# A change to a kernel

A Trainium2 kernel in Tile for eight cores. Each change is traced through the code before it is run; then its result is given, and at the end why.

## The inputs

From the reference program:

~~~python
D_MODEL = 1024
BATCH = 1
SEQ = 1024
DEPTH = 1
ATT_GROUPS = ((128, 1), (512, 4), (2048, 16))
ATT_HEADS_PER_GROUP = 4
ATT_HEADS = ATT_HEADS_PER_GROUP * len(ATT_GROUPS)
ATT_HEAD_DIM = 128
ATT_BLOCK = 128
ATT_W = ATT_HEADS * ATT_HEAD_DIM
ATT_OUT_W = ATT_HEADS_PER_GROUP * ATT_HEAD_DIM
RET_HEADS = 4
RET_QK_DIM = D_MODEL // RET_HEADS
RET_V_DIM = 2 * D_MODEL // RET_HEADS
RET_QK_W = RET_HEADS * RET_QK_DIM
RET_V_W = RET_HEADS * RET_V_DIM
RET_CHUNK = 128
D_FF = 4 * D_MODEL
IN_SPLITS = (ATT_W, ATT_W, ATT_W, RET_QK_W, RET_QK_W, RET_V_W, RET_V_W, D_MODEL, D_MODEL)
IN_W = sum(IN_SPLITS)
EPS = 1e-6
kernel_name = 'hybrid_dilated_attention_retention_block'
_drawn_inputs = setup_float32
def setup_float32(seed: int = 0) -> dict:
    key = jax.random.key(0)
    ks = jax.random.split(key, 14)
    def nrm(k, shape, scale):
        return scale * jax.random.normal(k, shape, jnp.float32)
    return {
        'x': nrm(ks[0], (BATCH, SEQ, D_MODEL), 1.0),
        'norm1_g': 1.0 + nrm(ks[1], (DEPTH, D_MODEL), 0.02),
        'w_in': nrm(ks[2], (DEPTH, D_MODEL, IN_W), D_MODEL ** -0.5),
        'q_norm_g': 1.0 + nrm(ks[3], (DEPTH, ATT_HEADS, ATT_HEAD_DIM), 0.02),
        'k_norm_g': 1.0 + nrm(ks[4], (DEPTH, ATT_HEADS, ATT_HEAD_DIM), 0.02),
        'ret_gn_g': 1.0 + nrm(ks[5], (DEPTH, RET_V_W), 0.02),
        'ret_gn_b': nrm(ks[6], (DEPTH, RET_V_W), 0.02),
        'w_proj_a': nrm(ks[7], (DEPTH, ATT_OUT_W, D_MODEL), ATT_OUT_W ** -0.5),
        'w_proj_b': nrm(ks[8], (DEPTH, RET_V_W, D_MODEL), RET_V_W ** -0.5),
        'w_out': nrm(ks[9], (DEPTH, D_MODEL, D_MODEL), D_MODEL ** -0.5),
        'norm2_g': 1.0 + nrm(ks[10], (DEPTH, D_MODEL), 0.02),
        'w_up': nrm(ks[11], (DEPTH, D_MODEL, D_FF), D_MODEL ** -0.5),
        'w_down': nrm(ks[12], (DEPTH, D_FF, D_MODEL), D_FF ** -0.5),
    }
def setup_float32(seed=0):
    import zlib
    import numpy as np
    out = dict(_drawn_inputs(seed))
    spreads = {}
    factors = {'norm1_g': 3.518,
     'q_norm_g': 8.0,
     'k_norm_g': 8.0,
     'ret_gn_g': 8.0,
     'ret_gn_b': 8.0,
     'norm2_g': 11.417}
    for name, (base, spread) in spreads.items():
        noise = np.random.default_rng([zlib.crc32(name.encode()), seed]).standard_normal(out[name].shape)
        drawn = base * np.exp(spread * noise) if base else spread * noise
        out[name] = jnp.asarray(drawn.astype(out[name].dtype))
    for name, factor in factors.items():
        out[name] = (out[name] * factor).astype(out[name].dtype)
    return out
def setup_inputs():
    return {k: jnp.asarray(v).astype(jnp.bfloat16) for k, v in setup_float32(0).items()}
~~~

## The kernel

This version passes the check below.

~~~python
import numpy as np
import ml_dtypes
import concourse.bass as bass
from concourse import mybir
BF = mybir.dt.bfloat16
F32 = mybir.dt.float32
ALU = mybir.AluOpType
ACT = mybir.ActivationFunctionType
EPS = 1e-6
P = 128
NEG = -1.0e30
MANUAL = {mybir.EngineType.PE}
LNEXP = "natural_log_exp_and_others"
GROUPS = [list(range(8))]
def input_shard_spec():
    return {}
def _att_bias():
    i = np.arange(128)[:, None].astype(np.float64)
    j = np.arange(128)[None, :].astype(np.float64)
    out = np.zeros((4, 128, 3, 256), np.float32)
    for p in range(4):
        for g, dil in enumerate((1, 4, 16)):
            slope = 2.0 ** (-8.0 * (g * 4 + p + 1) / 12.0)
            for kb in range(2):
                d = i - j + (128 if kb == 0 else 0)
                if g < 2:
                    ok = (d >= 0) & (d <= 128)
                    b = -slope * d * dil
                else:
                    ok = (d >= 0) & (d % 4 == 0)
                    b = -slope * d * 4
                out[p, :, g, kb * 128:(kb + 1) * 128] = np.where(ok, b, NEG)
    return out.reshape(4, 128, 768)
def _ret_table():
    b = np.arange(128)[:, None].astype(np.float64)
    c = np.arange(1024)[None, :].astype(np.float64)
    out = np.zeros((4, 128, 1024), np.float64)
    for p in range(4):
        lg = np.log(1.0 - 2.0 ** (-5.0 - p))
        d = c - b
        out[p] = np.where(d >= 0, np.exp(lg * np.maximum(d, 0.0)), 0.0) / 16.0
    return out.astype(ml_dtypes.bfloat16)
def _consts():
    eye = np.eye(128, dtype=np.float32)
    E = np.zeros((128, 4, 224), np.float32)
    for r in range(4):
        for i in range(r, 128, 4):
            E[i, r, 96 + (i - r) // 4] = 1.0
    H = np.zeros((128, 516), np.float32)
    for l in range(128):
        H[l, 4 * l + 3] = 1.0
    return np.concatenate([eye, E.reshape(128, 896), H], axis=1).astype(ml_dtypes.bfloat16)
def kernel(tc, ins, outs):
    nc = tc.nc
    out = outs[0]
    x = ins["x"][0]
    w_in = ins["w_in"][0].rearrange("(k p) c -> p k c", p=P)
    wproja = ins["w_proj_a"][0].rearrange("(k p) c -> p k c", p=P)
    wprojb = ins["w_proj_b"][0].rearrange("(k p) c -> p k c", p=P)
    wout_d = ins["w_out"][0].rearrange("(k p) c -> p k c", p=P)
    wup_d = ins["w_up"][0].rearrange("(k p) c -> p k c", p=P)
    wdn_d = ins["w_down"][0].rearrange("(k p) c -> p k c", p=P)
    c_bias = nc.inline_tensor(_att_bias(), name="c_bias")
    c_ret = nc.inline_tensor(_ret_table(), name="c_ret")
    c_mat = nc.inline_tensor(_consts(), name="c_mat")
    pid = nc.partition_id()
    spid = nc.sync.partition_id()
    pair = nc.sync.snap(spid // 2, min_val=0, max_val=3)
    vec, act, pe, pool, sp = nc.vector, nc.scalar, nc.tensor, nc.gpsimd, nc.sync
    def bank(ps, tag, dtype=F32, name=None):
        n = 512 if dtype == F32 else 1024
        return ps.tile([P, n], dtype, tag=tag, name=name or tag)
    with tc.sbuf_pool(name="base", bufs=1, side="left") as base, \
            tc.sbuf_pool(name="wlate", bufs=1, side="left") as wl:
        ident = base.tile([P, 128], BF, name="ident")
        ones = base.tile([P, 128], BF, name="ones")
        sr = base.tile([P, 16, 512], BF, name="sr")
        send = sr[:, 0:8, :]
        recv = sr[:, 8:16, :]
        gat = sr[:].rearrange("p (r a) f -> p r (a f)", a=2)
        x_own = base.tile([P, 1024], BF, name="x_own")
        xT_own = base.tile([P, 8, 128], BF, name="xT_own")
        xg_own = base.tile([P, 8, 128], BF, name="xg_own")
        rB_own = base.tile([P, 128], F32, name="rB_own")
        prow = base.tile([8, 128], BF, name="prow")
        pcol = base.tile([P, 8], F32, name="pcol")
        gBT = base.tile([P, 8, 128], BF, name="gBT")
        g2T = base.tile([P, 8, 128], BF, name="g2T")
        xt = [recv[:, 2 * t:2 * t + 2, :].rearrange("p a b -> p (a b)") if t < 4
              else send[:, 2 * (t - 4):2 * (t - 4) + 2, :].rearrange("p a b -> p (a b)") for t in range(8)]
        act.dma_start(out=ident[:], in_=c_mat[:, 0:128])
        for t in range(4):
            (sp if t % 2 == 0 else act).dma_start(out=xt[t], in_=x[t * P:(t + 1) * P, :])
        def load_x1():
            for t in range(4, 8):
                sp.dma_start(out=xt[t], in_=x[t * P:(t + 1) * P, :])
        pool.dma_start(out=prow[0:8, :], in_=ins["norm1_g"][0].rearrange("(k p) -> k p", p=P))
        vec.memset(ones[:], 1.0)
        act.preload_act_table_set(LNEXP)
        wout = wl.tile([P, 8, 1024], BF, name="wout")
        XT = wl.tile([P, 16, 512], BF, name="XT")
        W3 = wl.tile([P, 24, 512], BF, name="W3")
        wup0 = wl.tile([P, 8, 512], BF, name="wup0")
        wup = [wup0[:], W3[:, 0:8, :], W3[:, 8:16, :], W3[:, 16:24, :], XT[:, 0:8, :], XT[:, 8:16, :]]
        xT = XT[:].rearrange("p (k a) b -> p k (a b)", a=2)
        def w3(a, b, k):
            return W3[:, a:b, :].rearrange("p a b -> p (a b)").rearrange("p (k c) -> p k c", k=k)
        def load_up(i):
            sp.dma_start(out=wup[i], in_=wup_d[:, :, i * 512:(i + 1) * 512])
        right = tc.sbuf_pool(name="wproj", bufs=1, side="right")
        wp = right.__enter__()
        wpa = wp.tile([P, 4, 1024], BF, name="wpa")
        wpb = wp.tile([P, 16, 1024], BF, name="wpb")
        wgb = wp.tile([P, 8, 1024], BF, name="wgb")
        def prefetch():
            sp.dma_start(out=wgb[:], in_=w_in[:, :, 11776:12800])
            sp.dma_start(out=wpa[:], in_=wproja)
            sp.dma_start(out=wpb[:, 0:8, :], in_=wprojb[:, 0:8, :])
            sp.dma_start(out=wpb[:, 8:16, :], in_=wprojb[:, 8:16, :])
            sp.dma_start(out=wout[:], in_=wout_d)
            load_up(0)
        lnexp_after, pre_silu = [], []
        def nosync(later, earlier):
            tc.add_manual_dep(later.ins, earlier.ins.name,
                              mybir.DependencyInfo(mybir.DependencyClass.NoSync, mybir.DependencyReason.DATA), reason="table order")
        def rsqrt(dst, src, bias=0.0):
            a = act.activation(out=dst, in_=src, func=ACT.Ln, bias=bias)
            e = act.activation(out=dst, in_=dst, func=ACT.Exp, scale=-0.5)
            pre_silu.append(e)
            for p_ in lnexp_after:
                nosync(a, p_)
        def x_prep(ps, tag, ss, t, junk):
            tp = bank(ps, tag, BF)
            for k in range(8):
                pe.transpose(tp[:, k * 128:(k + 1) * 128], xt[t][:, k * 128:(k + 1) * 128], ident[:])
            vec.tensor_tensor(out=xT[:, :, t * 128:(t + 1) * 128],
                              in0=tp[:].rearrange("p (k t) -> p k t", k=8), in1=gBT[:], op=ALU.mult)
            act.activation(out=junk, in_=xt[t], func=ACT.Square, accum_out=ss[:, t:t + 1])
        def drive(units, *steps):
            for u in units:
                u()
                for g in steps:
                    next(g, None)
        def drain(g):
            for _ in g:
                pass
        def g_prep(ps, tag):
            tp = bank(ps, tag, BF)
            pe.transpose(tp[:, 0:8], prow[0:8, :], ident[0:8, 0:8])
            vec.tensor_copy(out=pcol[:, 0:8], in_=tp[:, 0:8])
            vec.tensor_copy(out=gBT[:], in_=pcol[:, 0:8].unsqueeze(2).to_broadcast([P, 8, 128]))
        def own_prep(ar, ps, tag):
            tp0 = bank(ps, tag, BF)
            pe.transpose(tp0[:, 0:8], prow2[0:8, :], ident[0:8, 0:8])
            g2c = ar.tile([P, 8], F32, name="g2c")
            vec.tensor_copy(out=g2c[:], in_=tp0[:, 0:8])
            pool.tensor_copy(out=g2T[:], in_=g2c[:].unsqueeze(2).to_broadcast([P, 8, 128]))
            tp = bank(ps, tag, BF)
            for k in range(8):
                pe.transpose(tp[:, k * 128:(k + 1) * 128], x_own[:, k * 128:(k + 1) * 128], ident[:])
            vec.tensor_copy(out=xT_own[:].rearrange("p k t -> p (k t)"), in_=tp[:])
            pool.tensor_tensor(out=xg_own[:], in0=xT_own[:], in1=gBT[:], op=ALU.mult)
            so = ar.tile([P, 1], F32, name="so")
            act.activation(out=x_own[:], in_=x_own[:], func=ACT.Square, accum_out=so[:])
            mo = ar.tile([P, 1], F32, name="mo")
            vec.tensor_scalar(out=mo[:], in0=so[:], scalar1=1.0 / 1024, scalar2=EPS, op0=ALU.mult, op1=ALU.add)
            ro = ar.tile([P, 1], F32, name="ro")
            rsqrt(ro[:], mo[:])
            rb = ar.tile([P, 128], BF, name="rbo", bufs=1)
            vec.tensor_scalar(out=rb[:], in0=ones[:], scalar1=ro[:], scalar2=None, op0=ALU.mult)
            rp = bank(ps, tag)
            pe.matmul(rp[:, 0:128], lhsT=rb[:], rhs=ident[:], start=True, stop=True)
            vec.tensor_copy(out=rB_own[:], in_=rp[:, 0:128])
        prow2 = base.tile([8, 128], BF, name="prow2")
        qrow = base.tile([6, 128], BF, name="qrow")
        def common_loads():
            pool.dma_start(out=prow2[:], in_=ins["norm2_g"][0].rearrange("(k p) -> k p", p=P))
            sp.dma_start(out=x_own[:], in_=x[bass.ds(spid * P, P), :])
        def retention():
            with tc.sbuf_pool(name="ret", bufs=1, side="left") as ar, \
                    tc.sbuf_pool(name="rwork", bufs=2, side="left") as wk_, \
                    tc.psum_pool(name="rps", bufs=1) as ps:
                ss = ar.tile([P, 8], F32, name="ss")
                wq, wk, wv, wg = w3(0, 4, 8), w3(4, 8, 8), W3[:, 8:16, :], W3[:, 16:24, :]
                rt = ar.tile([P, 1024], BF, name="rt")
                gnG = ar.tile([P, 512], BF, name="gnG")
                gnB = ar.tile([P, 512], BF, name="gnB")
                sp.dma_start(out=wq, in_=w_in[:, :, bass.ds(pair * 256 + 4608, 256)])
                sp.dma_start(out=wk, in_=w_in[:, :, bass.ds(pair * 256 + 5632, 256)])
                sp.dma_start(out=wv, in_=w_in[:, :, bass.ds(pair * 512 + 6656, 512)])
                sp.dma_start(out=wg, in_=w_in[:, :, bass.ds(pair * 512 + 8704, 512)])
                load_x1()
                sp.dma_start(out=rt[:], in_=c_ret[bass.ds(pair, 1), :, :].rearrange("a p c -> (a p) c"))
                sp.dma_start(out=gnG[:], in_=ins["ret_gn_g"][0:1, bass.ds(pair * 512, 512)].to_broadcast([P, 512]))
                sp.dma_start(out=gnB[:], in_=ins["ret_gn_b"][0:1, bass.ds(pair * 512, 512)].to_broadcast([P, 512]))
                common_loads()
                prefetch()
                qT = ar.tile([P, 2, 1024], BF, name="qT")
                kT = ar.tile([P, 2, 1024], BF, name="kT")
                v = ar.tile([P, 8, 512], BF, name="v")
                sgt = ar.tile([P, 8, 512], BF, name="sgt")
                G2 = ar.tile([P, 8, 512], BF, name="G2")
                mse = ar.tile([P, 8], F32, name="mse")
                r2 = ar.tile([P, 8], F32, name="r2")
                r1 = ar.tile([P, 8], F32, name="r1")
                epsr = ar.tile([P, 8], F32, name="epsr")
                sT = [ar.tile([P, (8 - j) * 128], BF, name=f"sT{j}") for j in range(8)]
                class PS:
                    def tile(self, shape, dtype, tag=None, name=None):
                        return ps.tile(shape, dtype, tag=tag, name=name, bufs={"tp": 2, "mm": 4, "o": 2}[tag])
                psx = PS()
                sched = tc.manual_schedule(engines=MANUAL)
                sched.__enter__()
                g_prep(psx, "tp")
                def stats(h):
                    s = slice(4 * h, 4 * h + 4)
                    vec.tensor_scalar(out=mse[:, s], in0=ss[:, s], scalar1=1.0 / 1024, scalar2=EPS, op0=ALU.mult, op1=ALU.add)
                    vec.reciprocal(out=r2[:, s], in_=mse[:, s])
                    rsqrt(r1[:, s], mse[:, s])
                    vec.tensor_scalar(out=epsr[:, s], in0=mse[:, s], scalar1=EPS, scalar2=None, op0=ALU.mult)
                def proj_T(dst, w, h, d):
                    pt = bank(psx, "mm")
                    for k in range(8):
                        pe.matmul(pt[:], lhsT=w[:, k, d * 128:(d + 1) * 128], rhs=xT[:, k, h * 512:(h + 1) * 512],
                                  start=(k == 0), stop=(k == 7))
                    act.copy(out=dst[:, d, h * 512:(h + 1) * 512], in_=pt[:])
                def proj_v(t):
                    pt = bank(psx, "mm")
                    for k in range(8):
                        pe.matmul(pt[:], lhsT=xT[:, k, t * 128:(t + 1) * 128], rhs=wv[:, k, :],
                                  start=(k == 0), stop=(k == 7))
                    act.activation(out=v[:, t, :], in_=pt[:], func=ACT.Copy, scale=r2[:, t:t + 1])
                silus = []
                def proj_g(t):
                    pt = bank(psx, "mm")
                    for k in range(8):
                        pe.matmul(pt[:], lhsT=xT[:, k, t * 128:(t + 1) * 128], rhs=wg[:, k, :],
                                  start=(k == 0), stop=(k == 7))
                    sl = act.activation(out=sgt[:, t, :], in_=pt[:], func=ACT.Silu, scale=r1[:, t:t + 1])
                    silus.append(sl)
                    for p_ in pre_silu:
                        nosync(sl, p_)
                    pool.tensor_tensor(out=G2[:, t, :], in0=sgt[:, t, :], in1=gnB[:], op=ALU.mult)
                    pool.tensor_tensor(out=sgt[:, t, :], in0=sgt[:, t, :], in1=gnG[:], op=ALU.mult)
                def qk(h, j):
                    q0 = max(j, 4 * h) * 128
                    n = (h + 1) * 512 - q0
                    pt = bank(psx, "mm")
                    for d in range(2):
                        pe.matmul(pt[:, 0:n], lhsT=kT[:, d, j * 128:(j + 1) * 128], rhs=qT[:, d, q0:q0 + n],
                                  start=(d == 0), stop=(d == 1))
                    o = q0 - j * 128
                    vec.tensor_tensor(out=sT[j][:, o:o + n], in0=pt[:, 0:n], in1=rt[:, o:o + n], op=ALU.mult)
                def av(i):
                    o = bank(psx, "o")
                    for j in range(i + 1):
                        pe.matmul(o[:], lhsT=sT[j][:, (i - j) * 128:(i - j + 1) * 128], rhs=v[:, j, :],
                                  start=(j == 0), stop=(j == i))
                    st = wk_.tile([P, 6], F32, tag="st", name="st")
                    mv = wk_.tile([P, 2], F32, tag="mv", name="mv")
                    rs = wk_.tile([P, 1], F32, tag="rs", name="rs")
                    nm = wk_.tile([P, 1], F32, tag="nm", name="nm")
                    vec.bn_stats(out=st[:], in_=o[:])
                    vec.bn_aggr(out=mv[:], in_=st[:])
                    rsqrt(rs[:], mv[:, 1:2], epsr[:, i:i + 1])
                    vec.tensor_scalar(out=nm[:], in0=mv[:, 0:1], scalar1=rs[:], scalar2=-1.0, op0=ALU.mult, op1=ALU.mult)
                    nr = wk_.tile([P, 512], BF, tag="nr", name="nr")
                    act.activation(out=nr[:], in_=o[:], func=ACT.Identity, bias=nm[:], scale=rs[:])
                    t1 = wk_.tile([P, 512], BF, tag="t1", name="t1")
                    vec.tensor_tensor(out=t1[:], in0=nr[:], in1=sgt[:, i, :], op=ALU.mult)
                    t2 = wk_.tile([P, 512], BF, tag="t2", name="t2")
                    vec.tensor_tensor(out=t2[:], in0=t1[:], in1=G2[:, i, :], op=ALU.add)
                    def fin():
                        tp = bank(psx, "tp", BF)
                        for c in range(4):
                            pe.transpose(tp[:, c * 128:(c + 1) * 128], t2[:, c * 128:(c + 1) * 128], ident[:])
                        act.copy(out=send[:, i, :], in_=tp[:, 0:512])
                    return fin
                def avs(chunks):
                    f = None
                    for i in chunks:
                        n = av(i)
                        yield
                        if f:
                            f()
                        f = n
                    yield
                    f()
                def junk():
                    return wk_.tile([P, 1024], BF, tag="junk", name="junk")[:]
                def xp(t):
                    x_prep(psx, "tp", ss, t, junk())
                for t in range(4):
                    xp(t)
                drive([lambda d=d: proj_T(qT, wq, 0, d) for d in range(2)])
                stats(0)
                drive([lambda d=d: proj_T(kT, wk, 0, d) for d in range(2)] + [lambda t=t: proj_v(t) for t in range(4)])
                for t in range(4, 8):
                    xp(t)
                qk(0, 0)
                qk(0, 1)
                qk(0, 2)
                qk(0, 3)
                drive([lambda d=d: proj_T(qT, wq, 1, d) for d in range(2)])
                stats(1)
                own_prep(wk_, psx, "tp")
                drive([lambda t=t: proj_g(t) for t in range(8)])
                load_up(3)
                pre = act.preload_act_table_set(LNEXP)
                for si in silus:
                    nosync(pre, si)
                lnexp_after.append(pre)
                g = avs(range(4))
                drive([lambda d=d: proj_T(kT, wk, 1, d) for d in range(2)], g)
                load_up(1)
                def v_qk(t):
                    proj_v(t)
                    qk(1, 2 * t - 8)
                    qk(1, 2 * t - 7)
                drive([lambda t=t: v_qk(t) for t in range(4, 8)], g)
                drain(g)
                for i in (2, 4, 5):
                    load_up(i)
                drain(avs(range(4, 8)))
                lnexp_after.clear()
                sched.__exit__(None, None, None)
        def attention():
            with tc.sbuf_pool(name="att", bufs=1, side="left") as ar, \
                    tc.sbuf_pool(name="awork", bufs=2, side="left") as wk_, \
                    tc.psum_pool(name="aps", bufs=1) as ps:
                ss = ar.tile([P, 8], F32, name="ss")
                wqk = [w3(2 * n, 2 * n + 2, 8) for n in range(6)]
                wv = w3(12, 18, 8).rearrange("p k (g c) -> p k g c", g=3)
                wga = w3(18, 22, 8)
                bias = ar.tile([P, 3, 256], F32, name="bias")
                cm = ar.tile([P, 1412], BF, name="cm")
                for m, nm in ((0, "q_norm_g"), (1, "k_norm_g")):
                    sp.dma_start(out=qrow[3 * m:3 * m + 3, :],
                                 in_=ins[nm][0].rearrange("(g h) d -> g h d", h=4)[:, bass.ds(pair, 1), :].rearrange("g h d -> (g h) d"))
                for g in range(3):
                    for m in range(2):
                        sp.dma_start(out=wqk[2 * g + m], in_=w_in[:, :, bass.ds(pair * 128 + (m * 1536 + g * 512), 128)])
                load_x1()
                sp.dma_start(out=cm[:], in_=c_mat[:, 128:1540])
                for g in range(3):
                    sp.dma_start(out=wv[:, :, g, :], in_=w_in[:, :, bass.ds(pair * 128 + (3072 + g * 512), 128)])
                sp.dma_start(out=bias[:].rearrange("p g c -> p (g c)"), in_=c_bias[bass.ds(pair, 1), :, :].rearrange("a p c -> (a p) c"))
                sp.dma_start(out=wga, in_=w_in[:, :, bass.ds(pair * 256 + 10752, 256)])
                common_loads()
                prefetch()
                E = cm[:, 0:896].rearrange("p (r c) -> p r c", r=4)
                H = cm[:, 896:1412]
                qT = [ar.tile([P, 1024], BF, name=f"qT{g}") for g in range(3)]
                kT = [ar.tile([P, 1024], BF, name=f"kT{g}") for g in range(3)]
                va = ar.tile([P, 8, 128], BF, name="va")
                vb = ar.tile([P, 8, 256], BF, name="vb")
                mse = ar.tile([P, 8], F32, name="mse")
                r1 = ar.tile([P, 8], F32, name="r1")
                epsr = ar.tile([P, 8], F32, name="epsr")
                hilo = ar.tile([P, 8, 2], BF, name="hilo")
                rS = ar.tile([P, 8], F32, name="rS")
                eB = ar.tile([P, 1024], BF, name="eB")
                rB = ar.tile([P, 1024], F32, name="rB")
                gqk = ar.tile([P, 6], F32, name="gqk")
                class PS:
                    def tile(self, shape, dtype, tag=None, name=None):
                        return ps.tile(shape, dtype, tag=tag, name=name, bufs={"g": 3, "mm": 3, "o": 1, "den": 1}[tag])
                psx = PS()
                sched = tc.manual_schedule(engines=MANUAL)
                sched.__enter__()
                g_prep(psx, "g")
                def stats(h):
                    s = slice(4 * h, 4 * h + 4)
                    vec.tensor_scalar(out=mse[:, s], in0=ss[:, s], scalar1=1.0 / 1024, scalar2=EPS, op0=ALU.mult, op1=ALU.add)
                    rsqrt(r1[:, s], mse[:, s])
                    vec.tensor_scalar(out=epsr[:, s], in0=mse[:, s], scalar1=EPS, scalar2=None, op0=ALU.mult)
                    vec.tensor_copy(out=hilo[:, s, 0], in_=r1[:, s])
                    vec.tensor_tensor(out=hilo[:, s, 1], in0=r1[:, s], in1=hilo[:, s, 0], op=ALU.subtract)
                    for src, dst in ((epsr, eB), (r1, rB)):
                        dg = wk_.tile([P, 4, 128], BF, tag="pB", name="dg")
                        vec.tensor_tensor(out=dg[:], in0=ident[:].unsqueeze(1).to_broadcast([P, 4, 128]),
                                          in1=src[:, s].unsqueeze(2).to_broadcast([P, 4, 128]), op=ALU.mult)
                        pb = bank(psx, "g")
                        pe.matmul(pb[:], lhsT=ones[:], rhs=dg[:].rearrange("p a b -> p (a b)"), start=True, stop=True)
                        act.copy(out=dst[:, h * 512:(h + 1) * 512], in_=pb[:])
                def stats_s(h):
                    s = slice(4 * h, 4 * h + 4)
                    pr = bank(psx, "g")
                    for r in range(4):
                        for j in range(4):
                            pe.matmul(pr[:, 2 * r:2 * r + 2], lhsT=E[:, r, 96 - 32 * j:224 - 32 * j], rhs=hilo[:, 4 * h + j, :],
                                      start=(j == 0), stop=(j == 3))
                    vec.tensor_reduce(out=rS[:, s], in_=pr[:, 0:8].rearrange("p (r t) -> p r t", t=2),
                                      axis=mybir.AxisListType.X, op=ALU.add)
                fins = []
                def proj_qk(h, g, m):
                    hs = slice(h * 512, (h + 1) * 512)
                    w = wqk[2 * g + m]
                    dst = (qT, kT)[m][g]
                    pt = bank(psx, "mm")
                    for k in range(8):
                        pe.matmul(pt[:], lhsT=w[:, k, :], rhs=xT[:, k, hs], start=(k == 0), stop=(k == 7))
                    sq = wk_.tile([P, 512], BF, tag="sq", name="sq")
                    act.activation(out=sq[:], in_=pt[:], func=ACT.Square)
                    vec.tensor_tensor(out=sq[:], in0=sq[:], in1=eB[:, hs], op=ALU.add)
                    def fin():
                        sp_ = bank(psx, "g")
                        pe.matmul(sp_[:], lhsT=ones[:], rhs=sq[:], start=True, stop=True)
                        rr = wk_.tile([P, 512], F32, tag="f", name="rr", bufs=3)
                        act.activation(out=rr[:], in_=sp_[:], func=ACT.Ln, scale=1.0 / 128)
                        act.activation(out=rr[:], in_=rr[:], func=ACT.Exp, scale=-0.5)
                        vec.scalar_tensor_tensor(out=dst[:, hs], in0=pt[:], scalar=gqk[:, 3 * m + g:3 * m + g + 1], in1=rr[:],
                                                 op0=ALU.mult, op1=ALU.mult)
                    fins.append(fin)
                    if len(fins) > 1:
                        fins.pop(0)()
                def tok_s(ap, h, r):
                    return ap[:, h * 512:(h + 1) * 512].rearrange("p (l r) -> p l r", r=4)[:, :, r]
                def proj_va(t):
                    pt = bank(psx, "mm")
                    for k in range(8):
                        pe.matmul(pt[:, 0:128], lhsT=xT[:, k, t * 128:(t + 1) * 128], rhs=wv[:, k, 0, :],
                                  start=(k == 0), stop=(k == 7))
                    act.activation(out=va[:, t, :], in_=pt[:, 0:128], func=ACT.Copy, scale=r1[:, t:t + 1])
                def proj_vb(t):
                    pt = bank(psx, "mm")
                    for k in range(8):
                        pe.matmul(pt[:, 0:256], lhsT=tok_s(xT[:, k, :], t // 4, t % 4), rhs=wv[:, k, 1:3, :].rearrange("p a b -> p (a b)"),
                                  start=(k == 0), stop=(k == 7))
                    act.activation(out=vb[:, t, :], in_=pt[:, 0:256], func=ACT.Copy, scale=rS[:, t:t + 1])
                def soft(h):
                    mA = wk_.tile([P, 4], BF, tag="mA", name="mA")
                    mB = wk_.tile([P, 4], BF, tag="mB", name="mB")
                    sA, sB = [], []
                    for u in range(4):
                        c = 4 * h + u
                        nA = 128 if c == 0 else 256
                        k0 = 0 if c == 0 else (c - 1) * 128
                        pt = bank(psx, "g")
                        pe.matmul(pt[:, 0:nA], lhsT=qT[0][:, c * 128:(c + 1) * 128], rhs=kT[0][:, k0:k0 + nA], start=True, stop=True)
                        s = wk_.tile([P, 256], F32, tag=f"sA{u}", name="sA", bufs=1)
                        vec.tensor_tensor_reduce(out=s[:, 0:nA], in0=pt[:, 0:nA], in1=bias[:, 0, 256 - nA:256], scale=1.0, scalar=NEG,
                                                 op0=ALU.add, op1=ALU.max, accum_out=mA[:, u:u + 1])
                        sA.append((s, nA))
                        nB = 128 * (h + 1)
                        pt = bank(psx, "g")
                        for g in (1, 2):
                            if h == 0:
                                keys = tok_s(kT[g], 0, u)
                            else:
                                keys = kT[g][:].rearrange("p (l r) -> p l r", r=4)[:, :, u]
                            pe.matmul(pt[:, (g - 1) * nB:g * nB], lhsT=tok_s(qT[g], h, u), rhs=keys, start=True, stop=True)
                        s = wk_.tile([P, 512], F32, tag=f"sB{u}", name="sB", bufs=1)
                        vec.tensor_tensor_reduce(out=s[:, 0:2 * nB].rearrange("p (g n) -> p g n", g=2),
                                                 in0=pt[:, 0:2 * nB].rearrange("p (g n) -> p g n", g=2),
                                                 in1=bias[:, 1:3, 256 - nB:256], scale=1.0, scalar=NEG,
                                                 op0=ALU.add, op1=ALU.max, accum_out=mB[:, u:u + 1])
                        sB.append((s, nB))
                        yield
                    pm = bank(psx, "g")
                    for r in range(4):
                        for j in range(4):
                            pe.matmul(pm[:, r:r + 1], lhsT=E[:, r, 96 - 32 * j:224 - 32 * j], rhs=mA[:, j:j + 1],
                                      start=(j == 0), stop=(j == 3))
                    for j in range(4):
                        for r in range(4):
                            o = 3 - r + 128 * j
                            pe.matmul(pm[:, 4 + j:5 + j], lhsT=H[:, o:o + 128], rhs=mB[:, r:r + 1],
                                      start=(r == 0), stop=(r == 3))
                    nM = wk_.tile([P, 8], F32, tag="nM", name="nM")
                    vec.tensor_tensor(out=nM[:, 0:4], in0=pm[:, 0:4], in1=mB[:], op=ALU.max)
                    vec.tensor_tensor(out=nM[:, 4:8], in0=pm[:, 4:8], in1=mA[:], op=ALU.max)
                    nN = wk_.tile([P, 8], F32, tag="nN", name="nN")
                    vec.tensor_scalar(out=nN[:], in0=nM[:], scalar1=-1.0, scalar2=None, op0=ALU.mult)
                    yield
                    oT = bank(psx, "o")
                    dn = bank(psx, "den")
                    pts = []
                    for u in range(4):
                        s, nA = sA[u]
                        pA = wk_.tile([P, 256], BF, tag="pA", name="pA")
                        act.activation(out=pA[:, 0:nA], in_=s[:, 0:nA], func=ACT.Exp, bias=nN[:, 4 + u:5 + u])
                        s, nB = sB[u]
                        pB = wk_.tile([P, 512], BF, tag="pB", name="pB")
                        act.activation(out=pB[:, 0:2 * nB], in_=s[:, 0:2 * nB], func=ACT.Exp, bias=nN[:, u:u + 1])
                        tp = bank(psx, "g", BF)
                        n = 0
                        for b in range(nA // 128):
                            pe.transpose(tp[:, n * 128:(n + 1) * 128], pA[:, b * 128:(b + 1) * 128], ident[:])
                            n += 1
                        for b in range(2 * nB // 128):
                            pe.transpose(tp[:, n * 128:(n + 1) * 128], pB[:, b * 128:(b + 1) * 128], ident[:])
                            n += 1
                        pT = wk_.tile([P, 768], BF, tag=f"pT{u}", name="pT", bufs=1)
                        vec.tensor_copy(out=pT[:, 0:n * 128], in_=tp[:, 0:n * 128])
                        pts.append((pT, nA // 128, nB // 128))
                        yield
                    for u in range(4):
                        pT, a, _ = pts[u]
                        c = 4 * h + u
                        for b in range(a):
                            kb = c - (a - 1) + b
                            for dst, lhs in ((oT, va[:, kb, :]), (dn, ones[:])):
                                pe.matmul(dst[:, u * 128:(u + 1) * 128], lhsT=lhs, rhs=pT[:, b * 128:(b + 1) * 128],
                                          start=(u == 0 and b == 0), stop=False, skip_group_check=True)
                    yield
                    for u in range(4):
                        pT, a, nb = pts[u]
                        for g in range(2):
                            for b in range(nb):
                                n = a + g * nb + b
                                kt = 4 * b + u if h == 1 else u
                                last = g == 1 and b == nb - 1
                                for dst, lhs in ((oT, vb[:, kt, g * 128:(g + 1) * 128]), (dn, ones[:])):
                                    pe.matmul(dst[:].rearrange("p (l r) -> p l r", r=4)[:, :, u], lhsT=lhs,
                                              rhs=pT[:, n * 128:(n + 1) * 128], start=False, stop=last, skip_group_check=True)
                        yield
                    rc = wk_.tile([P, 512], F32, tag="f", name="rc", bufs=3)
                    act.activation(out=rc[:], in_=dn[:], func=ACT.Ln)
                    act.activation(out=rc[:], in_=rc[:], func=ACT.Exp, scale=-1.0)
                    vec.tensor_tensor(out=send[:, 4 * h:4 * h + 4, 0:128], in0=oT[:].rearrange("p (s t) -> p s t", s=4),
                                      in1=rc[:].rearrange("p (s t) -> p s t", s=4), op=ALU.mult)
                def gate_a(h, j):
                    hs = slice(h * 512, (h + 1) * 512)
                    if True:
                        pt = bank(psx, "mm")
                        for k in range(8):
                            pe.matmul(pt[:], lhsT=wga[:, k, j * 128:(j + 1) * 128], rhs=xT[:, k, hs], start=(k == 0), stop=(k == 7))
                        z = wk_.tile([P, 512], F32, tag="f", name="z", bufs=3)
                        vec.tensor_tensor(out=z[:], in0=pt[:], in1=rB[:, hs], op=ALU.mult)
                        vec.tensor_scalar(out=z[:], in0=z[:], scalar1=-80.0, scalar2=None, op0=ALU.max)
                        act.activation(out=z[:], in_=z[:], func=ACT.Exp, scale=-1.0)
                        act.activation(out=z[:], in_=z[:], func=ACT.Ln, bias=1.0)
                        act.activation(out=send[:, 4 * h:4 * h + 4, 128 + 128 * j:256 + 128 * j],
                                       in_=z[:].rearrange("p (s t) -> p s t", s=4), func=ACT.Exp, scale=-1.0)
                def gq_prep():
                    tp = bank(psx, "g", BF)
                    pe.transpose(tp[:, 0:6], qrow[0:6, :], ident[0:6, 0:6])
                    vec.tensor_scalar(out=gqk[:, 0:3], in0=tp[:, 0:3], scalar1=128.0 ** -0.5, scalar2=None, op0=ALU.mult)
                    vec.tensor_copy(out=gqk[:, 3:6], in_=tp[:, 3:6])
                def xp(t):
                    x_prep(psx, "g", ss, t, wk_.tile([P, 1024], BF, tag="f", name="junk", bufs=3)[:])
                for t in range(4):
                    xp(t)
                gq_prep()
                stats(0)
                for n in range(6):
                    proj_qk(0, n // 2, n % 2)
                for t in range(4, 8):
                    xp(t)
                fins.pop(0)()
                pool.memset(send[:, :, 384:512], 0.0)
                stats_s(0)
                stats(1)
                g0 = soft(0)
                drive([lambda t=t: proj_vb(t) for t in range(4)] + [lambda t=t: proj_va(t) for t in range(4)], g0)
                stats_s(1)
                drive([lambda n=n: proj_qk(1, n // 2, n % 2) for n in range(6)], g0)
                drain(g0)
                fins.pop(0)()
                g1 = soft(1)
                drive([lambda t=t: proj_vb(t) for t in range(4, 8)] + [lambda t=t: proj_va(t) for t in range(4, 8)], g1)
                own_prep(wk_, psx, "g")
                drive([lambda n=n: gate_a(n // 2, n % 2) for n in range(4)], g1)
                for i in range(1, 6):
                    load_up(i)
                drain(g1)
                sched.__exit__(None, None, None)
        with tc.If(pid % 2 == 0) as cmp:
            retention()
        with cmp.Else():
            attention()
        with tc.sbuf_pool(name="post", bufs=1, side="left") as po, tc.psum_pool(name="tps", bufs=8) as tps:
            wup += [po.tile([P, 8, 512], BF, name=f"wup{i}")[:] for i in range(6, 8)]
            wd = [po.tile([P, 32, 512], BF, name="wd0")]
            with tc.manual_schedule(engines={mybir.EngineType.Pool}), \
                    tc.collective(replica_groups=GROUPS, shared_outs=[recv], sems=1) as cc:
                (rsem,) = cc.sems
                inc = cc.remote_dma_broadcast_einops(recv, send, remote_sem=rsem, rearrange="R p S f -> S p R f")
                cc.wait_inc(rsem, inc, acquire=[recv])
                for i in range(6, 8):
                    pool.dma_start(out=wup[i], in_=wup_d[:, :, i * 512:(i + 1) * 512])
                for i in range(2):
                    pool.dma_start(out=wd[0][:, 16 * i:16 * i + 16, :], in_=wdn_d[:, 16 * i:16 * i + 16, 0:512])
            def q4(ap):
                return ap.rearrange("p (c t) -> p c t", c=4)
            sgb = po.tile([P, 8, 128], BF, name="sgb")
            for hb in range(2):
                pt = bank(tps, "t")
                for c in range(4):
                    for k in range(8):
                        ct = 4 * hb + c
                        pe.matmul(pt[:, c * 128:(c + 1) * 128], lhsT=wgb[:, k, ct * 128:(ct + 1) * 128], rhs=xg_own[:, k, :],
                                  start=(k == 0), stop=(k == 7))
                z = po.tile([P, 4, 128], F32, tag="z", name="z")
                vec.tensor_tensor(out=z[:], in0=q4(pt[:]), in1=rB_own[:].unsqueeze(1).to_broadcast([P, 4, 128]), op=ALU.mult)
                act.activation(out=sgb[:, 4 * hb:4 * hb + 4, :], in_=z[:], func=ACT.Sigmoid)
            yT = po.tile([P, 8, 128], BF, name="yT")
            for hb in range(2):
                pA, pB = bank(tps, "t"), bank(tps, "t")
                for c in range(4):
                    ct = 4 * hb + c
                    for k in range(4):
                        pe.matmul(pA[:, c * 128:(c + 1) * 128], lhsT=wpa[:, k, ct * 128:(ct + 1) * 128], rhs=recv[:, 2 * k + 1, 0:128],
                                  start=(k == 0), stop=(k == 3))
                t1 = po.tile([P, 4, 128], F32, tag="y1", name="y1")
                for i in range(2):
                    vec.tensor_tensor(out=t1[:, 2 * i:2 * i + 2, :], in0=q4(pA[:])[:, 2 * i:2 * i + 2, :],
                                      in1=recv[:, 2 * (2 * hb + i) + 1, 128:384].rearrange("p (a b) -> p a b", a=2), op=ALU.mult)
                for c in range(4):
                    ct = 4 * hb + c
                    for k in range(16):
                        pe.matmul(pB[:, c * 128:(c + 1) * 128], lhsT=wpb[:, k, ct * 128:(ct + 1) * 128],
                                  rhs=recv[:, 2 * (k // 4), (k % 4) * 128:(k % 4 + 1) * 128], start=(k == 0), stop=(k == 15))
                t2 = po.tile([P, 4, 128], F32, tag="y2", name="y2")
                vec.tensor_tensor(out=t2[:], in0=q4(pB[:]), in1=sgb[:, 4 * hb:4 * hb + 4, :], op=ALU.mult)
                vec.tensor_tensor(out=yT[:, 4 * hb:4 * hb + 4, :], in0=t1[:], in1=t2[:], op=ALU.add)
            right.__exit__(None, None, None)
            with tc.sbuf_pool(name="late", bufs=1, side="right") as la:
                wd.append(la.tile([P, 32, 512], BF, name="wd1"))
                for i in range(2):
                    sp.dma_start(out=wd[1][:, 16 * i:16 * i + 16, :], in_=wdn_d[:, 16 * i:16 * i + 16, 512:1024])
                hT = la.tile([P, 32, 128], BF, name="hT")
                x2T = la.tile([P, 8, 128], BF, name="x2T")
                xg2 = la.tile([P, 8, 128], BF, name="xg2")
                xps = [bank(tps, "t"), bank(tps, "t")]
                for kh in range(2):
                    for hb in range(2):
                        for c in range(4):
                            ct = 4 * hb + c
                            for k in range(4 * kh, 4 * kh + 4):
                                pe.matmul(xps[hb][:, c * 128:(c + 1) * 128], lhsT=wout[:, k, ct * 128:(ct + 1) * 128], rhs=yT[:, k, :],
                                          start=(k == 0 and c == 0), stop=(k == 7), skip_group_check=True)
                for hb in range(2):
                    s = slice(4 * hb, 4 * hb + 4)
                    vec.tensor_tensor(out=x2T[:, s, :], in0=q4(xps[hb][:]), in1=xT_own[:, s, :], op=ALU.add)
                    vec.tensor_tensor(out=xg2[:, s, :], in0=x2T[:, s, :], in1=g2T[:, s, :], op=ALU.mult)
                o_sb = la.tile([P, 1024], BF, name="o_sb")
                x2 = la.tile([P, 1024], BF, name="x2")
                sq = la.tile([P, 8, 128], BF, name="sq2")
                rr = la.tile([P, 1], F32, name="rr2")
                mm = la.tile([P, 1], F32, name="mm2")
                act.activation(out=sq[:], in_=x2T[:], func=ACT.Square)
                for ub in range(8):
                    pt = bank(tps, "t")
                    for c in range(4):
                        f = 4 * ub + c
                        for k in range(8):
                            pe.matmul(pt[:, c * 128:(c + 1) * 128], lhsT=wup[f // 4][:, k, (f % 4) * 128:(f % 4 + 1) * 128], rhs=xg2[:, k, :],
                                      start=(k == 0), stop=(k == 7))
                    rl = la.tile([P, 512], F32, tag="rl", name="rl", bufs=2)
                    act.activation(out=rl[:], in_=pt[:], func=ACT.Relu)
                    vec.tensor_tensor(out=hT[:, 4 * ub:4 * ub + 4, :], in0=q4(pt[:]), in1=q4(rl[:]), op=ALU.mult)
                    if ub == 1:
                        p2 = bank(tps, "t")
                        for k in range(8):
                            pe.matmul(p2[:, 0:1], lhsT=sq[:, k, :], rhs=ones[:, 0:1], start=(k == 0), stop=(k == 7))
                        vec.tensor_scalar(out=mm[:], in0=p2[:, 0:1], scalar1=1.0 / 1024, scalar2=EPS, op0=ALU.mult, op1=ALU.add)
                        vec.reciprocal(out=rr[:], in_=mm[:])
                        p3 = bank(tps, "t", BF)
                        for k in range(8):
                            pe.transpose(p3[:, k * 128:(k + 1) * 128], x2T[:, k, :], ident[:])
                        act.copy(out=x2[:], in_=p3[:])
                with tc.collective(replica_groups=GROUPS, shared_outs=[gat], sems=5) as cc:
                    for n, (a, b) in enumerate(((0, 256), (256, 512), (512, 768), (768, 896), (896, 1024))):
                        pt = bank(tps, "t")
                        w = wd[a // 512]
                        for f in range(32):
                            pe.matmul(pt[:, 0:b - a], lhsT=hT[:, f, :], rhs=w[:, f, a % 512:a % 512 + b - a], start=(f == 0), stop=(f == 31))
                        vec.scalar_tensor_tensor(out=o_sb[:, a:b], in0=pt[:, 0:b - a], scalar=rr[:], in1=x2[:, a:b], op0=ALU.mult, op1=ALU.add)
                        inc = cc.remote_dma_broadcast_einops(gat[:, :, a:b], o_sb[:, a:b], remote_sem=cc.sems[n], repeat="R p f -> S p R f")
                        cc.wait_inc(cc.sems[n], inc, acquire=[gat[:, :, a:b]])
                        sp.dma_start(out=out[0].rearrange("(r p) f -> p r f", p=P)[:, :, a:b], in_=gat[:, :, a:b])
~~~

## The check

Each version is built for the chip and then run in the instruction-level simulator with its race detector on. The run must end, and the outputs must be finite and agree with the reference within bounds. A version can fail by a data race, a semaphore race, a deadlock, NaN or inf, wrong values, a read of memory that it has not written, or a refusal by the build. The simulator fills memory that was never written with NaN and refuses most reads of bytes that still belong to an earlier tile. Tile gives a tile its slot at its first write; tiles of one tag take their slots in the order in which the code first writes them, while other ready work may be reordered; a deadlock over slots is found when the kernel is built.

## Change 1, to the kernel above

~~~diff
--- before.py
+++ after.py
@@ -135,6 +135,7 @@
                 pe.transpose(tp[:, k * 128:(k + 1) * 128], xt[t][:, k * 128:(k + 1) * 128], ident[:])
             vec.tensor_tensor(out=xT[:, :, t * 128:(t + 1) * 128],
                               in0=tp[:].rearrange("p (k t) -> p k t", k=8), in1=gBT[:], op=ALU.mult)
+        def x_sq(ss, t, junk):
             act.activation(out=junk, in_=xt[t], func=ACT.Square, accum_out=ss[:, t:t + 1])
         def drive(units, *steps):
             for u in units:
@@ -144,6 +145,10 @@
         def drain(g):
             for _ in g:
                 pass
+        def warm(ps, tag):
+            tp = bank(ps, tag)
+            for k in range(32):
+                pe.matmul(tp[:, 0:128], lhsT=ones[:], rhs=ones[:], start=True, stop=True)
         def g_prep(ps, tag):
             tp = bank(ps, tag, BF)
             pe.transpose(tp[:, 0:8], prow[0:8, :], ident[0:8, 0:8])
@@ -168,6 +173,7 @@
             rsqrt(ro[:], mo[:])
             rb = ar.tile([P, 128], BF, name="rbo", bufs=1)
             vec.tensor_scalar(out=rb[:], in0=ones[:], scalar1=ro[:], scalar2=None, op0=ALU.mult)
+            yield
             rp = bank(ps, tag)
             pe.matmul(rp[:, 0:128], lhsT=rb[:], rhs=ident[:], start=True, stop=True)
             vec.tensor_copy(out=rB_own[:], in_=rp[:, 0:128])
@@ -207,10 +213,11 @@
                 sT = [ar.tile([P, (8 - j) * 128], BF, name=f"sT{j}") for j in range(8)]
                 class PS:
                     def tile(self, shape, dtype, tag=None, name=None):
-                        return ps.tile(shape, dtype, tag=tag, name=name, bufs={"tp": 2, "mm": 4, "o": 2}[tag])
+                        return ps.tile(shape, dtype, tag=tag, name=name, bufs={"tp": 2, "mm": 3, "o": 3}[tag])
                 psx = PS()
                 sched = tc.manual_schedule(engines=MANUAL)
                 sched.__enter__()
+                warm(psx, "tp")
                 g_prep(psx, "tp")
                 def stats(h):
                     s = slice(4 * h, 4 * h + 4)
@@ -288,23 +295,23 @@
                     f()
                 def junk():
                     return wk_.tile([P, 1024], BF, tag="junk", name="junk")[:]
-                def xp(t):
-                    x_prep(psx, "tp", ss, t, junk())
+                def xp(t, sq=True):
+                    x_prep(psx, "tp", ss, t, None)
+                    if sq:
+                        x_sq(ss, t, junk())
                 for t in range(4):
                     xp(t)
                 drive([lambda d=d: proj_T(qT, wq, 0, d) for d in range(2)])
                 stats(0)
-                drive([lambda d=d: proj_T(kT, wk, 0, d) for d in range(2)] + [lambda t=t: proj_v(t) for t in range(4)])
-                for t in range(4, 8):
-                    xp(t)
-                qk(0, 0)
-                qk(0, 1)
-                qk(0, 2)
-                qk(0, 3)
-                drive([lambda d=d: proj_T(qT, wq, 1, d) for d in range(2)])
+                drive([lambda d=d: proj_T(kT, wk, 0, d) for d in range(2)])
+                drive([lambda t=t: (proj_v(t), xp(t + 4)) for t in range(4)])
+                own = own_prep(wk_, psx, "tp")
+                drive([lambda d=d: proj_T(qT, wq, 1, d) for d in range(2)], own)
                 stats(1)
-                own_prep(wk_, psx, "tp")
-                drive([lambda t=t: proj_g(t) for t in range(8)])
+                for t in range(8):
+                    proj_g(t)
+                    if t < 4:
+                        qk(0, t)
                 load_up(3)
                 pre = act.preload_act_table_set(LNEXP)
                 for si in silus:
@@ -319,8 +326,7 @@
                     qk(1, 2 * t - 7)
                 drive([lambda t=t: v_qk(t) for t in range(4, 8)], g)
                 drain(g)
-                for i in (2, 4, 5):
-                    load_up(i)
+                load_up(2)
                 drain(avs(range(4, 8)))
                 lnexp_after.clear()
                 sched.__exit__(None, None, None)
@@ -368,6 +374,7 @@
                 psx = PS()
                 sched = tc.manual_schedule(engines=MANUAL)
                 sched.__enter__()
+                warm(psx, "g")
                 g_prep(psx, "g")
                 def stats(h):
                     s = slice(4 * h, 4 * h + 4)
@@ -402,8 +409,8 @@
                         pe.matmul(pt[:], lhsT=w[:, k, :], rhs=xT[:, k, hs], start=(k == 0), stop=(k == 7))
                     sq = wk_.tile([P, 512], BF, tag="sq", name="sq")
                     act.activation(out=sq[:], in_=pt[:], func=ACT.Square)
-                    vec.tensor_tensor(out=sq[:], in0=sq[:], in1=eB[:, hs], op=ALU.add)
                     def fin():
+                        vec.tensor_tensor(out=sq[:], in0=sq[:], in1=eB[:, hs], op=ALU.add)
                         sp_ = bank(psx, "g")
                         pe.matmul(sp_[:], lhsT=ones[:], rhs=sq[:], start=True, stop=True)
                         rr = wk_.tile([P, 512], F32, tag="f", name="rr", bufs=3)
@@ -457,6 +464,7 @@
                                                  op0=ALU.add, op1=ALU.max, accum_out=mB[:, u:u + 1])
                         sB.append((s, nB))
                         yield
+                    yield
                     pm = bank(psx, "g")
                     for r in range(4):
                         for j in range(4):
@@ -539,31 +547,41 @@
                     vec.tensor_scalar(out=gqk[:, 0:3], in0=tp[:, 0:3], scalar1=128.0 ** -0.5, scalar2=None, op0=ALU.mult)
                     vec.tensor_copy(out=gqk[:, 3:6], in_=tp[:, 3:6])
                 def xp(t):
-                    x_prep(psx, "g", ss, t, wk_.tile([P, 1024], BF, tag="f", name="junk", bufs=3)[:])
+                    x_prep(psx, "g", ss, t, None)
+                def xs(t):
+                    x_sq(ss, t, wk_.tile([P, 1024], BF, tag="f", name="junk", bufs=3)[:])
                 for t in range(4):
                     xp(t)
+                    xs(t)
                 gq_prep()
+                proj_qk(0, 0, 0)
                 stats(0)
-                for n in range(6):
+                for n in range(1, 6):
                     proj_qk(0, n // 2, n % 2)
-                for t in range(4, 8):
-                    xp(t)
+                    if n > 1:
+                        xp(n + 2)
+                stats_s(0)
+                g0 = soft(0)
+                proj_vb(0)
                 fins.pop(0)()
+                xs(4)
+                drive([lambda t=t: (proj_vb(t), xs(t + 4)) for t in range(1, 4)], g0)
+                drive([lambda t=t: proj_va(t) for t in range(2)], g0)
+                stats(1)
                 pool.memset(send[:, :, 384:512], 0.0)
-                stats_s(0)
-                stats(1)
-                g0 = soft(0)
-                drive([lambda t=t: proj_vb(t) for t in range(4)] + [lambda t=t: proj_va(t) for t in range(4)], g0)
-                stats_s(1)
+                drive([lambda t=t: proj_va(t) for t in range(2, 4)], g0)
                 drive([lambda n=n: proj_qk(1, n // 2, n % 2) for n in range(6)], g0)
                 drain(g0)
+                load_up(1)
+                own = own_prep(wk_, psx, "g")
+                gate_a(0, 0)
                 fins.pop(0)()
                 g1 = soft(1)
-                drive([lambda t=t: proj_vb(t) for t in range(4, 8)] + [lambda t=t: proj_va(t) for t in range(4, 8)], g1)
-                own_prep(wk_, psx, "g")
-                drive([lambda n=n: gate_a(n // 2, n % 2) for n in range(4)], g1)
-                for i in range(1, 6):
-                    load_up(i)
+                drive([lambda n=n: gate_a(n // 2, n % 2) for n in range(1, 4)], g1)
+                stats_s(1)
+                drive([lambda t=t: proj_vb(t) for t in range(4, 8)] + [lambda t=t: proj_va(t) for t in range(4, 8)], g1, own)
+                load_up(2)
+                load_up(3)
                 drain(g1)
                 sched.__exit__(None, None, None)
         with tc.If(pid % 2 == 0) as cmp:
@@ -578,7 +596,7 @@
                 (rsem,) = cc.sems
                 inc = cc.remote_dma_broadcast_einops(recv, send, remote_sem=rsem, rearrange="R p S f -> S p R f")
                 cc.wait_inc(rsem, inc, acquire=[recv])
-                for i in range(6, 8):
+                for i in range(4, 8):
                     pool.dma_start(out=wup[i], in_=wup_d[:, :, i * 512:(i + 1) * 512])
                 for i in range(2):
                     pool.dma_start(out=wd[0][:, 16 * i:16 * i + 16, :], in_=wdn_d[:, 16 * i:16 * i + 16, 0:512])
~~~

### Trace

1. The diff, hunk by hunk.
   - `x_prep` loses its Square; the new `x_sq(ss, t, junk)` holds it.
   - New `warm(ps, tag)`: 32 matmuls of `ones` by `ones` into columns 0:128 of one bank.
   - `own_prep` gains a `yield` before `rp` and becomes a generator.
   - Retention tags: "mm" 4 to 3, "o" 2 to 3.
   - Retention order: x tiles 4..7 between `proj_v`, `own_prep` during the second `qT` projection, `qk(0,t)` between `proj_g`. `load_up(4)` and `load_up(5)` leave.
   - Attention: `warm`; the `eB` add moves into `fin`; `soft` has an extra `yield`; the phases are reordered; loads 4 and 5 leave.
   - Post: the pool loop runs over `range(4, 8)`.

2. PSUM. Retention has 2+3+3 = 8 banks, attention 3+3+1+1 = 8. The PSUM page of the Trainium skill gives 8 banks of 2 KiB per partition, so both fit exactly. SBUF gains no tile; the junk tiles keep their tags and sizes.

3. `warm`. Does it read anything unwritten? `vec.memset(ones[:], 1.0)` precedes it in code and Tile tracks that dependency. Each matmul has `start=True, stop=True`, 128 fp32 columns in one bank. Nobody reads the result; the slot is released by PE's own last write, and its next user is again PE with transposes. The next real data there overwrites. No other engine touches the bank meanwhile.

4. Does the generator `own_prep` always run to its end? In retention, `drive` over two units calls `next(own)` twice: after unit 0 it runs to the `yield`, after unit 1 it writes `rB_own` and stops. In attention eight units follow, so the second call comes after `proj_vb(5)`. Both branches therefore write `xT_own`, `xg_own`, `g2T` and `rB_own` before post. `rb` has one buffer and one allocation.

5. Retention data. `proj_v(t)` for t = 0..3 scales by `r2[:, t]`, written in `stats(0)` from squares 0..3. The units `(proj_v(t), xp(t + 4))` write xT tokens 512..1023 and ss 4..7. The later `qT` half 1 projection reads those tokens; `stats(1)` reads ss 4..7 and precedes every `proj_g`, so r1[4..7] exists. `qk(0, t)` for t = 0..3 uses q and k of half 0, both complete, and finishes before `avs(range(4))` reads sT[0..3].

6. Table order edges. Could a Silu edge close a cycle? `pre_silu` collects the rsqrt of `stats(0)`, own and `stats(1)`, all created before the first `proj_g`. Their inputs need only earlier transposes and loads. `lnexp_after` is filled only after the last Silu, and the rsqrt calls in `av` come later still. The edges all point forward in code order, hence no cycle.

7. Retention slots under the manual PE order. Each "mm" bank is read by ACT or DVE in the unit that wrote it; "o" likewise inside `av`. `t2` is held until its `fin`, one chunk later, and has two buffers. A third "mm" user never waits for an instruction later in code.

8. Attention before `stats(0)`. `proj_qk(0,0,0)` now runs first; would it read `eB` unwritten? The add sits in `fin`, and with `len(fins) == 1` nothing is popped. The first pop comes inside the n = 1 call, after `stats(0)` wrote half 0 of `eB`. gqk comes from `gq_prep` before. sq: n+1 is allocated while n is held, which is two of two; n+2 follows fin n. "mm" holds at most two such banks.

9. x tiles 4..7. `if n > 1: xp(n + 2)` gives n = 2..5, so t = 4, 5, 6, 7. `xs(4)` is separate, and the units t = 1, 2, 3 run xs(5), xs(6), xs(7). All four precede `stats(1)`, and precede `pool.memset(send[:, :, 384:512], 0.0)`, which overwrites bytes of xt[4..7]. Code order gives Tile a write-after-read dependency there, and later writes to `send` come after too.

10. `soft(0)` steps. Yields are 4 score blocks, the empty one, the maxima, 4 transposes, the A product, 4 B products: 15. The last half-0 `fin` (kT[2]) is popped before the first step. The drives give 3, then 2, then 2, then 6 steps. Step 11, the A product, falls within the `proj_qk(1, ...)` drive; va[0..3] and vb[0..3] are written by then. Between steps 5 and 7 `stats(1)` uses tag "pB" for dg, while `pB` itself is first allocated at step 7, so none is held across it.

11. `soft(1)` steps. The last `fin` of half 1 is popped before `g1`, so q and k are whole. Gates 1..3 give steps 1..3. The drive of eight units gives steps 4..11: step 4 is the last score block, 5 empty, 6 maxima, 7..10 transposes, 11 the A product. Step 11 comes just after `proj_va(7)`, so va[3..7] exists under that name with no step to spare. `stats_s(1)` writes rS[4..7] before `proj_vb(4)`. The B products run in `drain(g1)`.

12. Tag "f", three buffers, mixed users: junk, rr, rc, z. Each has its last access inside one code block, so no holder waits on a later allocation. In the place `gate_a(0, 0)` then `fins.pop(0)()`, z precedes rr in both PE order and tag order; "mm" holds the waiting pt plus the gate's. "o" and "den" of `soft(1)` are first written after `drain(g0)` consumed the former pair. sA, sB and pT with one buffer are also consumed by then.

13. Weight reuse. `load_up(1)` overwrites W3 0:8, wqk[0..3]: issued after the last `proj_qk`. `load_up(2)` covers 8:16, wqk[4], wqk[5] and part of wv: after `proj_va(7)`. `load_up(3)` covers 16:24, wv and wga: after every gate and value projection. In retention 3 follows wg, 1 follows wq and wk, 2 follows wv. Each later write is a tracked dependency.

14. wup[4] and wup[5] are XT halves, now loaded by pool in post after both branches. The list has eight entries when the loop runs, and ub = 4 and 5 read them later through a tracked access. The additional Pool descriptors: a [128, 8, 512] load has 1024 runs, so 2048 more, about 8192 in all. A 16-partition ring of 16 KiB each holds 16384 descriptors of 16 bytes by the DMA page's layout, so even all at once they fit. The DMAs stand behind the receive wait on pool, which needs nothing from them.

15. Weighing. No read before its writer, no slot held across a later need, no unordered pair turned up. The riskiest new access is the A product of `soft(1)` reading va[7] at step 11; it is closed by the drive running `proj_va(7)` before its `next(g1)`. The forecast is a pass, with residual doubt about the builder's scheduling of slots.

Verdict before the run: it passes the check (chance of passing: 88 in 100).

### Result

The version passed the check.

## Why change 1 passed

A near version read memory that it had not written, or went out of bounds:

~~~text
concourse.bass_interp.WorkerFailure: Worker process crashed during simulation: 2 (exit code 1), 4 (exit code 1), 6 (exit code 1), 8 (exit code 1)
Worker 2 raised RuntimeError: Attempt to read data for sbuf tensor eB_948 (id: 132) accessed memory that's uninitialized
(The other workers' errors are in this exception's `raised`, and on stderr.)
~~~

From that version to this one:

~~~diff
--- before.py
+++ after.py
@@ -410,6 +410,6 @@
                     sq = wk_.tile([P, 512], BF, tag="sq", name="sq")
                     act.activation(out=sq[:], in_=pt[:], func=ACT.Square)
-                    vec.tensor_tensor(out=sq[:], in0=sq[:], in1=eB[:, hs], op=ALU.add)
                     def fin():
+                        vec.tensor_tensor(out=sq[:], in0=sq[:], in1=eB[:, hs], op=ALU.add)
                         sp_ = bank(psx, "g")
                         pe.matmul(sp_[:], lhsT=ones[:], rhs=sq[:], start=True, stop=True)
@@ -562,5 +562,4 @@
                         xp(n + 2)
                 stats_s(0)
-                pool.memset(send[:, :, 384:512], 0.0)
                 g0 = soft(0)
                 proj_vb(0)
@@ -570,4 +569,5 @@
                 drive([lambda t=t: proj_va(t) for t in range(2)], g0)
                 stats(1)
+                pool.memset(send[:, :, 384:512], 0.0)
                 drive([lambda t=t: proj_va(t) for t in range(2, 4)], g0)
                 drive([lambda n=n: proj_qk(1, n // 2, n % 2) for n in range(6)], g0)
@@ -580,5 +580,4 @@
                 drive([lambda n=n: gate_a(n // 2, n % 2) for n in range(1, 4)], g1)
                 stats_s(1)
-                next(g1, None)
                 drive([lambda t=t: proj_vb(t) for t in range(4, 8)] + [lambda t=t: proj_va(t) for t in range(4, 8)], g1, own)
                 load_up(2)
~~~

The rule comes from the check's description and the message: bytes read must already have been written. Change 1 moves `proj_qk(0, 0, 0)` ahead of `stats(0)`, and `stats(0)` is the first writer of `eB`, through `act.copy(out=dst[:, h * 512:(h + 1) * 512], in_=pb[:])`. In the starting kernel, `stats(0)` ran before every `proj_qk(0, ...)`, so the add could stand in the body.

The version that passed puts `vec.tensor_tensor(out=sq[:], in0=sq[:], in1=eB[:, hs], op=ALU.add)` inside `fin`. The first call only appends: `len(fins)` is 1, so `if len(fins) > 1` pops nothing. The pop comes inside `proj_qk` for n = 1, after `stats(0)` has filled half 0. The half 1 adds follow `stats(1)` in the same way.

The near version keeps the add in the body, so its first call reads `eB[:, 0:512]` with no earlier writer in code. Its message says exactly that: `eB_948` "accessed memory that's uninitialized". The failing workers are 2, 4, 6 and 8, which fits the four cores on the attention arm, the only arm with `eB`. The message names the tensor but not the instruction; in the printed lines, that add is its only reader.

A chip run of either version: not run.

The trace in hindsight. Step 8 decided it: it asked whether `eB` is read unwritten and closed that on the deferred `fin` and the pop at n = 1; the near version has that add in the body instead of in `fin`.

Step 14 is false in "The DMAs stand behind the receive wait on pool": `cc.wait_inc` here, on `rsem` and without `block_collective=True`, executes nothing and holds no engine. Later accesses of `recv` wait; these loads write `wup` and `wd[0]`. What guards the `XT` halves is the dependency on their earlier readers.

The other counts hold on recounting: 15 yields in `soft`, 13 steps driven in `soft(0)`, step 11 after `proj_va(7)`, 8192 Pool runs. The pass settles the residual doubt about the builder's slots.

To carry over. When a producer phase such as `stats(0)` is moved behind the first call of its consumer, find the consumer's read of the produced tile and check that it is deferred past the first write. A closure popped one call later can be enough.
